# A change to a kernel

A Trainium2 kernel in raw Bass for eight cores. Each change is traced through the code before it is run; then its result is given, and at the end why.

## The inputs

From the reference program:

~~~python
D_MODEL = 1024
BATCH = 8
SEQ = 4096
DEPTH = 2
D_MIX = D_MODEL
D_A = D_MIX // 2
D_B = D_MIX - D_A
CHUNK = 128
H_A = 4
HD_A = D_A // H_A
H_B = 4
HD_B = D_B // H_B
CONV_W = 31
D_FF = 4 * D_MODEL
IN_COLS = 2 * D_A + 2 * D_B
EPS = 1e-6
def setup_inputs(seed: int = 0) -> dict:
    key = jax.random.key(seed)
    ks = jax.random.split(key, 20)
    f32 = jnp.float32
    nrm = lambda k, shape, scale: jax.random.normal(k, shape, f32) * scale
    return {
        "x": jax.random.normal(ks[0], (BATCH, SEQ, D_MODEL), f32),
        "norm1_g": 1.0 + nrm(ks[1], (DEPTH, D_MODEL), 0.05),
        "w_in": nrm(ks[2], (DEPTH, D_MODEL, IN_COLS), D_MODEL ** -0.5),
        "sgu_ln_g": 1.0 + nrm(ks[3], (DEPTH, D_A), 0.05),
        "sgu_ln_b": nrm(ks[4], (DEPTH, D_A), 0.02),
        "sgu_w": nrm(ks[5], (DEPTH, H_A, CHUNK, CHUNK), CHUNK ** -0.5),
        "sgu_b": 1.0 + nrm(ks[6], (DEPTH, H_A, CHUNK), 0.1),
        "conv_w": nrm(ks[7], (DEPTH, CONV_W, D_B), CONV_W ** -0.5),
        "conv_b": nrm(ks[8], (DEPTH, D_B), 0.02),
        "conv_ln_g": 1.0 + nrm(ks[9], (DEPTH, D_B), 0.05),
        "conv_ln_b": nrm(ks[10], (DEPTH, D_B), 0.02),
        "w_out": nrm(ks[11], (DEPTH, D_MIX, D_MODEL), D_MIX ** -0.5),
        "norm2_g": 1.0 + nrm(ks[12], (DEPTH, D_MODEL), 0.05),
        "w_ff1": nrm(ks[13], (DEPTH, D_MODEL, D_FF), D_MODEL ** -0.5),
        "w_ff2": nrm(ks[14], (DEPTH, D_FF, D_MODEL), D_FF ** -0.5),
        "final_g": 1.0 + nrm(ks[15], (D_MODEL,), 0.05),
    }
~~~

## The kernel

This version passes the check below. Parts that the changes do not touch are left out, as marked.

~~~python
import numpy as np
from contextlib import ExitStack
import concourse.bass as bass
import concourse.mybir as mybir
from concourse.bass_utils import run_bass_kernel_spmd
F32 = mybir.dt.float32
BF16 = mybir.dt.bfloat16
AF = mybir.ActivationFunctionType
ALU = mybir.AluOpType
AX = mybir.AxisListType
D = 1024
T = 4096
TB = 1024
# ... lines 14 to 18 left out
PH = 4
NM = TB // PH
NQ = (KW - 1 + PH - 1) // PH + 1
HALO = NQ - 1
NS = NQ * PH
O_G1, O_G2, O_GF, O_SLG, O_SLB, O_CB, O_CG, O_CBE = 0, 16, 32, 40, 48, 56, 88, 120
NPV = 152
T_WS, T_BIAS, T_TAP = 0, 1024, 2048
NPT = 2048 + 32 * NS
LI = 2
SLOTS = 8
FILLS = [("wi", 2), ("wi", 3), ("wi", 1), ("wi", 0)] + [("tap", g) for g in range(4)] + [("wo", 0), ("wo", 1)]
# ... lines 31 to 40 left out
def slot_of(i, *fill):
    return (i * NFILL + FILL_NO[fill]) % SLOTS
def done_with(i, fill):
    kind = fill[0]
    if kind == "wi":
        return {2: ("proj", i, 1, 3), 3: ("proj", i, 1, 3), 1: ("v", i, 7), 0: ("u", i, 3, 1)}[fill[1]]
    if kind == "tap":
        return ("conv", i, fill[1])
    if kind == "wo":
        return ("wout", i, 1, 4 * fill[1] + 3)
    if kind == "w1":
        return ("ff1", i, fill[1], 1, 4 * fill[2] + 3)
    return ("ff2", i, fill[1], 1, 4 * fill[2] + 3)
def slot_before(i, *fill):
    n = i * NFILL + FILL_NO[fill] - SLOTS
    return done_with(n // NFILL, FILLS[n % NFILL]) if n >= 0 else None
def following(na, nb):
    out = [[] for _ in range(na)]
    ia = ib = 0
    while ia < na or ib < nb:
        if ib >= nb or (ia < na and ia * nb <= ib * na):
# ... lines 62 to 66 left out
class Counts:
    def __init__(self, nc, stack, known):
        self.nc, self.stack, self.known = nc, stack, known
        self.handle, self.value, self.now = {}, {}, {}
    def sem(self, kind):
        if kind not in self.handle:
            self.handle[kind] = self.stack.enter_context(self.nc.semaphore("s_" + kind))
        return self.handle[kind]
    def tick(self, kind, *key, by=1):
        self.value[kind] = self.value.get(kind, 0) + by
        self.now[(kind,) + key] = self.value[kind]
        return self.sem(kind), by
    def dma(self, kind, *key):
        return self.tick(kind, *key, by=16)
# ... lines 81 to 83 left out
    def wait_ge(self, kind, *key):
        v = self.counts.known.get((kind,) + key)
        if v is None:
            assert not self.counts.known, (kind,) + key
            return
        if self.seen.get(kind, 0) < v:
            self.engine.wait_ge(self.counts.sem(kind), v)
            self.seen[kind] = v
def build_once(known):
    nc = bass.Bass("TRN2", target_bir_lowering=False)
    xT = nc.dram_tensor("xT", [D, T], F32, kind="ExternalInput").ap()
    w_in = nc.dram_tensor("w_in", [2 * D, 2048], F32, kind="ExternalInput").ap()
# ... lines 96 to 98 left out
    pv_d = nc.dram_tensor("pv", [128, NPV], F32, kind="ExternalInput").ap()
    pt_d = nc.dram_tensor("pt", [128, NPT], F32, kind="ExternalInput").ap()
# ... lines 101 to 106 left out
    C = Counts(nc, st, known)
# ... lines 108 to 110 left out
    H = sb("H", [128, 8, TB], BF16)
    MIX = sb("MIX", [128, 8, TB], BF16)
    U = sb("U", [128, 4, TB], BF16)
    VN = sb("VN", [128, 8, 512], BF16)
    Fb = sb("F", [128, 2, 8, 512], BF16)
    GP = sb("GP", [128, 4, PH, HALO + NM], BF16)
# ... lines 117 to 122 left out
    W = sb("W", [128, SLOTS, 8, 512], BF16)
    TP8 = sb("TP8", [128, 32, 128], BF16)
    NSF = sb("NSF", [128, 512], F32)
    PV = sb("PV", [128, NPV], F32)
    TAPS = sb("TAPS", [128, 32, NS], BF16)
    MASK = sb("MASK", [128, 32], BF16)
    WM = sb("WM", [128, 8, 128], BF16)
    ADD = sb("ADD", [128, 8, 128], F32)
    ONESB = sb("ONESB", [128, 128], BF16)
    SEL = sb("SEL", [128, 128], BF16)
    ONESJ = sb("ONESJ", [128, 128], BF16)
    NEGJ = sb("NEGJ", [128, 128], BF16)
    CBS = sb("CBS", [128, 8], F32)
# ... lines 136 to 143 left out
    def bank(b, n=1):
        return PSA[:, b * 512:(b + n) * 512]
# ... lines 146 to 150 left out
    PT = F_f32[:, 0:NPT]
    NJF = F_f32[:, NPT:NPT + 128]
# ... lines 153 to 156 left out
    def tsl(tt):
        return slice(tt * 512, (tt + 1) * 512)
# ... lines 159 to 162 left out
    def mixv(kc, tt):
        return MIX[:, kc, :].rearrange("p (j m) -> p j m", j=PH)[:, :, tt * 128:(tt + 1) * 128]
    def pvc(off, i):
        return PV[:, off + i: off + i + 1]
    def xs(dc, tt):
        return X[:, dc, tsl(tt)]
# ... lines 169 to 172 left out
    def tapflat(slot):
        return W[:, slot, :, :].rearrange("p a b -> p (a b)")
    def mean_ap(gi):
        return RT[:, gi // 2, (gi % 2) * NM:(gi % 2 + 1) * NM]
    relu_slots = [SIG[:, 0, :], SIG[:, 1, :], RT[:, 0, :], RT[:, 1, :]]
    NL = LI * NB
    def place(i):
        return i // LI, i % LI
    def is_last(i):
        return i % LI == LI - 1
    def has_more(i):
# ... lines 184 to 190 stand in the diff
    def expand(parts):
        return [(n, k) for n, c in parts for k in range(c)]
    def tensor_program():
        pe, on = nc.tensor, Waits(nc.tensor, C)
        emptied = {}
        turn = {"banks": [0, 1, 2, 3, 4, 5], "k": 0}
        def set_banks(banks):
# ... lines 198 to 202 left out
        def claim(b, *by):
            if b in emptied:
                on.wait_ge(*emptied[b])
            emptied[b] = by
        def weights_in(i, *fill):
            if i == 0 and fill[0] == "wi" and fill[1] >= 2:
                return
            if fill[0] == "tap":
                if i >= LI:
                    on.wait_ge("tapld%d" % fill[1], i)
                return
            on.wait_ge("w%d" % slot_of(i, *fill), i, fill)
        def norm_sum(i, n, tt, buf):
            b = 6 + tt
            claim(b, "ln", i, n, tt)
            for dc in range(8):
                on.wait_ge("sq", i, n, tt, dc)
                mm = pe.matmul(bank(b), lhsT=ONESB[:], rhs=sqbuf(buf, dc), start=(dc == 0), stop=(dc == 7))
            mm.then_inc(*C.tick("ss", i, n, tt))
        def gated(i, tt, gi):
            sv, sg = slot_of(i, "wi", 2), slot_of(i, "wi", 3)
            weights_in(i, "wi", 2)
# ... lines 225 to 245 stand in the diff
            b = V_BANK[tc]
            claim(b, "gv", i, tc)
            for dc in range(8):
                on.wait_ge("h", i, "n1", tc // 4, dc)
                mm = pe.matmul(bank(b), lhsT=H[:, dc, tc * 128:(tc + 1) * 128], rhs=W[:, s, dc, :],
                               start=(dc == 0), stop=(dc == 7))
            mm.then_inc(*C.tick("v", i, tc))
        def u_mm(i, cc, tt):
            s = slot_of(i, "wi", 0)
            weights_in(i, "wi", 0)
            b = U_BANK[cc][tt]
            claim(b, "ug", i, cc, tt)
            for dc in range(8):
                mm = pe.matmul(bank(b), lhsT=W[:, s, dc, cc * 128:(cc + 1) * 128], rhs=H[:, dc, tsl(tt)],
                               start=(dc == 0), stop=(dc == 7))
            mm.then_inc(*C.tick("u", i, cc, tt))
        def conv_mm(i, gi):
            l = i % LI
            tapf = tapflat(slot_of(i, "tap", gi))
# ... lines 265 to 268 left out
            for a in range(PH):
                b = b0 + a // 2
                if a % 2 == 0:
                    claim(b, "evac", i, gi)
                if i < LI:
                    on.wait_ge("taps", i, gi, a)
                    on.wait_ge("tap8", i, gi)
                o = bank(b)[:, (a % 2) * NM:(a % 2 + 1) * NM]
                for q in range(NQ):
                    lhs = tapf[:, (a * 8 + q) * 128:(a * 8 + q + 1) * 128] if q < 8 else TP8[:, (l * 4 + gi) * 4 + a, :]
                    mm = pe.matmul(o, lhsT=lhs, rhs=GP[:, gi, a, HALO - q:HALO - q + NM],
                                   start=(q == 0), stop=(q == NQ - 1))
            mm.then_inc(*C.tick("conv", i, gi))
        def conv_mean(i, gi):
            b = MEAN_BANK[gi]
            claim(b, "cmean", i, gi)
            on.wait_ge("csum", i, gi)
            pe.matmul(bank(b)[:, 0:NM], lhsT=NEGJ[:], rhs=CS[:, gi % 2, :], start=True,
                      stop=True).then_inc(*C.tick("mean", i, gi))
        def conv_var(i, pair):
            b = VAR_BANK[pair]
            claim(b, "cln", i, pair)
            for k in range(2):
                on.wait_ge("csq", i, 2 * pair + k)
                for a in range(PH):
                    mm = pe.matmul(bank(b)[:, k * NM:(k + 1) * NM], lhsT=ONESJ[:],
                                   rhs=SQ[:, k, a * NM:(a + 1) * NM], start=(a == 0), stop=(a == PH - 1))
            mm.then_inc(*C.tick("var", i, pair))
        def sgu_mm(i, h, cg):
            l = i % LI
            b = SGU_BANK[h][cg]
            claim(b, "sgu1", i, h, cg)
            for k in range(4):
                tc = cg * 4 + k
                on.wait_ge("vn", i, tc)
                mm = pe.matmul(bank(b)[:, k * 128:(k + 1) * 128], lhsT=VN[:, tc, h * 128:(h + 1) * 128],
                               rhs=WM[:, l * 4 + h, :], start=True, stop=True)
            mm.then_inc(*C.tick("sgu", i, h, cg))
        def wout_mm(i, tt, dco, b, kcs):
            s = slot_of(i, "wo", dco // 4)
            weights_in(i, "wo", dco // 4)
            for kc in kcs:
                if kc < 4:
                    on.wait_ge("sgu2", i, kc, tt)
                else:
                    on.wait_ge("gather%d" % (kc - 4), i)
                mm = pe.matmul(bank(b), lhsT=W[:, s, kc, (dco % 4) * 128:(dco % 4 + 1) * 128], rhs=mixv(kc, tt),
                               start=(kc == 0), stop=(kc == 7))
            if kcs[-1] == 7:
                mm.then_inc(*C.tick("wout", i, tt, dco))
                wout_bank[(i, tt, dco)] = b
        def wout_whole(i, tt, dco):
            b = next_bank()
            claim(b, "xo", i, tt, dco)
            wout_mm(i, tt, dco, b, range(8))
        def ff1_mm(i, q, tt, hc):
            s = slot_of(i, "w1", q, hc // 4)
            weights_in(i, "w1", q, hc // 4)
            b = next_bank()
            claim(b, "f", i, q, tt, hc)
            ff1_bank[(i, q, tt, hc)] = b
            for dc in range(8):
                on.wait_ge("h", i, "n2", tt, dc)
                mm = pe.matmul(bank(b), lhsT=W[:, s, dc, (hc % 4) * 128:(hc % 4 + 1) * 128], rhs=H[:, dc, tsl(tt)],
                               start=(dc == 0), stop=(dc == 7))
            mm.then_inc(*C.tick("ff1", i, q, tt, hc))
        def ff2_mm(i, q, tt, dco):
            s = slot_of(i, "w2", q, dco // 4)
            weights_in(i, "w2", q, dco // 4)
            b = next_bank()
            claim(b, "xf", i, q, tt, dco)
            ff2_bank[(i, q, tt, dco)] = b
            for hc in range(8):
                on.wait_ge("f", i, q, tt, hc)
                mm = pe.matmul(bank(b), lhsT=W[:, s, hc, (dco % 4) * 128:(dco % 4 + 1) * 128], rhs=Fb[:, tt, hc, :],
                               start=(hc == 0), stop=(hc == 7))
            mm.then_inc(*C.tick("ff2", i, q, tt, dco))
        on.wait_ge("sel")
        claim(0, "jones")
        pe.matmul(bank(0)[:, 0:128], lhsT=SEL[:], rhs=SEL[:], start=True, stop=True).then_inc(*C.tick("selmm"))
        on.wait_ge("ones")
        norm_sum(0, "n1", 0, "u")
        for i in range(NL):
            more, last = has_more(i), is_last(i)
# ... lines 353 to 359 stand in the diff
                        norm_sum(i, "n1", 1, "u")
                    if carry[k][0] == "fs":
                        norm_sum(i - 1, "nf", 1, "v")
            for gi in range(4):
                gated(i, 1, gi)
# ... lines 365 to 376 stand in the diff
            v_mm(i, 0)
            conv_mm(i, 0)
            v_mm(i, 1)
            conv_mean(i, 0)
            conv_mm(i, 1)
            v_mm(i, 2)
# ... lines 383 to 402 left out
            for dco in range(7):
# ... lines 404 to 406 left out
                claim(OUT_BANK[dco], "xo", i, 0, dco)
# ... lines 408 to 413 left out
            norm_sum(i, "n2", 0, "v")
            for dco in range(1, 8):
                wout_whole(i, 1, dco)
            for q in range(3):
                for hc in range(8):
                    ff1_mm(i, q, 0, hc)
                    if q == 0 and hc == 0:
                        norm_sum(i, "n2", 1, "u")
                for hc in range(8):
                    ff1_mm(i, q, 1, hc)
                pre = expand([("sq", 8), ("ss", 1)]) if more and q == 2 else []
                fol = following(16, len(pre))
                for k in range(16):
                    ff2_mm(i, q, k // 8, k % 8)
                    for j in fol[k]:
                        if pre[j][0] == "ss":
                            norm_sum(i + 1, "n1", 0, "u")
# ... lines 431 to 436 left out
            for hc in range(8):
                ff1_mm(i, 3, 1, hc)
                for j in fol[hc]:
                    if side[j][0] == "fs":
                        norm_sum(i, "nf", 0, "v")
                    elif side[j][0] == "ss0":
                        norm_sum(i + 1, "n1", 0, "u")
                    elif side[j][0] == "ss1":
                        norm_sum(i + 1, "n1", 1, "u")
            for dco in range(8):
                ff2_mm(i, 3, 1, dco)
        norm_sum(NL - 1, "nf", 1, "v")
    def side_of(i):
        if not is_last(i):
            return expand([("ss0", 1), ("h0", 8)])
        return expand([("fs", 1), ("fx", 10)] + ([("sq1", 8), ("ss1", 1)] if has_more(i) else []))
    def scalar_program():
        act, on = nc.scalar, Waits(nc.scalar, C)
        def square(i, n, tt, dc, src, buf):
# ... lines 456 to 468 stand in the diff
                        on.wait_ge("ss", i, "n2" if tt == 0 else "nf", 0)
# ... lines 470 to 479 stand in the diff
            on.wait_ge("ss", i, n, tt)
            if free is not None:
                on.wait_ge(*free)
            act.activation(out=ns, in_=bank(6 + tt), func=AF.Ln, bias=EPSC[:], scale=1.0 / D).then_inc(*C.tick("ln", i, n, tt))
            on.wait_ge("ln", i, n, tt)
            act.activation(out=ns, in_=ns, func=AF.Exp, scale=-0.5).then_inc(*C.tick("rstd", i, n, tt))
        def rstd1(i, tt):
            rstd(i, "n1", tt, NSD[:, tt, :], ("h", i - 1, "n2", tt, 7) if i else None)
# ... lines 488 to 492 left out
        def tanh(i, tt, gi):
            on.wait_ge("proj", i, tt, gi)
            if tt == 0 and gi < 2 and i > 0:
                on.wait_ge("f", i - 1, 3, 1, 7)
            elif tt or gi >= 2:
                on.wait_ge("glu", i, *((tt, gi - 2) if gi >= 2 else (0, gi + 2)))
            act.activation(out=SIG[:, gi % 2, :], in_=bank(proj_banks.get((i, tt, gi), (0, 0))[1]), func=AF.Sigmoid
                           ).then_inc(*C.tick("tanh", i, tt, gi))
        def v_gelu(i, tc):
            on.wait_ge("v", i, tc)
            if i == 0:
                on.wait_ge("add")
                on.wait_ge("wm")
                on.wait_ge("tapcast")
            elif tc == 0:
                on.wait_ge("ff2", i - 1, 3, 1, 7)
            act.activation(out=gv(tc), in_=bank(V_BANK[tc]), func=AF.Gelu).then_inc(*C.tick("gv", i, tc))
        def u_gelu(i, cc, tt):
            on.wait_ge("u", i, cc, tt)
            if cc == 0:
                on.wait_ge("ss", i, "n1", 1)
            act.activation(out=U[:, cc, tsl(tt)], in_=bank(U_BANK[cc][tt]),
                           func=AF.Gelu).then_inc(*C.tick("ug", i, cc, tt))
        def conv_mean(i, gi):
# ... lines 517 to 519 left out
            act.activation(out=mean_ap(gi), in_=bank(MEAN_BANK[gi])[:, 0:NM],
                           func=AF.Identity).then_inc(*C.tick("cmean", i, gi))
        def conv_sq(i, gi):
# ... lines 523 to 525 left out
            elif i > 0:
                on.wait_ge("sgu2", i - 1, 3, 1)
            act.activation(out=SQ[:, gi % 2, :], in_=cc_buf(gi), func=AF.Square).then_inc(*C.tick("csq", i, gi))
        def ln_conv(i, p):
# ... lines 530 to 532 left out
            act.activation(out=RT[:, p, :], in_=bank(VAR_BANK[p]), func=AF.Ln, bias=EPSC[:],
# ... lines 534 to 555 left out
        def relu(i, q, tt, hc):
# ... lines 557 to 559 left out
                p = k - 4
                on.wait_ge("f", i, p // 16, (p // 8) % 2, p % 8)
            elif k < 2:
                on.wait_ge("silu", i, 2)
            else:
                on.wait_ge("cnorm", i, 3)
            act.activation(out=relu_slots[k % 4], in_=bank(ff1_bank.get((i, q, tt, hc), 0)),
# ... lines 567 to 587 stand in the diff
            for gi in range(4):
                tanh(i, 1, gi)
            warm(AF.Gelu)
            v_gelu(i, 0)
            v_gelu(i, 1)
            conv_mean(i, 0)
            conv_sq(i, 0)
# ... lines 595 to 624 left out
            for dco in range(8):
                square(i, "n2", 0, dco, xs, "v")
            square(i, "n2", 1, 0, xs, "u")
            n2_rstd(i, 0)
            for dco in range(1, 8):
                square(i, "n2", 1, dco, xs, "u")
            for q in range(3):
# ... lines 632 to 637 left out
                if more and q == 2:
                    for dc in range(8):
                        square(i + 1, "n1", 0, dc, ms, "u")
                    rstd(i + 1, "n1", 0, NSD[:, 0, :], ("h", i, "n2", 0, 7))
            for hc in range(8):
                relu(i, 3, 0, hc)
            for dco in range(8):
                if last:
                    square(i, "nf", 0, dco, xs, "v")
                else:
                    square(i + 1, "n1", 0, dco, xs, "u")
            side = side_of(i)
            fol = following(8, len(side))
            for hc in range(8):
                relu(i, 3, 1, hc)
                for j in fol[hc]:
                    what, dc = side[j]
                    if what == "fs":
                        rstdf(i, 0)
                    elif what == "sq1":
                        square(i + 1, "n1", 1, dc, ms, "u")
                    elif what == "ss0":
                        rstd1(i + 1, 0)
                    elif what == "ss1":
                        rstd1(i + 1, 1)
            for dco in range(8):
                if last:
                    square(i, "nf", 1, dco, xs, "v")
                else:
                    square(i + 1, "n1", 1, dco, xs, "u")
        rstdf(NL - 1, 1)
    def vector_program():
        dve, on = nc.vector, Waits(nc.vector, C)
        def norm_h(i, n, tt, dc, src):
            l = i % LI
            on.wait_ge("pv", 0)
            on.wait_ge("rstd", i, n, tt)
            if n == "n2":
                on.wait_ge("u", i, 3, tt)
            elif i > 0:
                on.wait_ge("ff1", i - 1, 3, tt, 7)
            if src is ms:
                on.wait_ge("xm%d" % dc, i, tt)
            ho, ns, xa = H[:, dc, tsl(tt)], NSD[:, tt, :], src(dc, tt)
            dve.scalar_tensor_tensor(out=ho, in0=xa, scalar=pvc(O_G1 if n == "n1" else O_G2, l * 8 + dc), in1=ns,
                                     op0=ALU.mult, op1=ALU.mult).then_inc(*C.tick("h", i, n, tt, dc))
        def final_x(i, tt, dc):
# ... lines 685 to 687 left out
            dve.scalar_tensor_tensor(out=xs(dc, tt), in0=xs(dc, tt), scalar=pvc(O_GF, dc), in1=NSF[:], op0=ALU.mult,
# ... lines 689 to 692 left out
        def gate(i, tt, gi):
            on.wait_ge("tanh", i, tt, gi)
            if i and not is_last(i):
                on.wait_ge("h", i, "n1", 1, 7)
            if i and is_last(i):
                on.wait_ge("wout", i - 1, 1, 7)
            dve.tensor_tensor(out=phases(mixv(4 + gi, tt)), in0=chunks(SIG[:, gi % 2, :]),
                              in1=chunks(bank(proj_banks.get((i, tt, gi), (0, 0))[0])), op=ALU.mult).then_inc(*C.tick("glu", i, tt, gi))
        def taps(i, k):
            l, gi, a = i % LI, k // 5, k % 5 - 1
            if a < 0:
                lg = l * 16 + gi * 4
                on.wait_ge("mask")
                on.wait_ge("tapcast")
                dve.tensor_tensor(out=TP8[:, lg:lg + 4, :].rearrange("p g (c s) -> p g c s", c=32),
                                  in0=TAPS[:, lg:lg + 4, 32:36].unsqueeze(2).to_broadcast([128, 4, 32, 4]),
                                  in1=MASK[:].unsqueeze(1).unsqueeze(3).to_broadcast([128, 4, 32, 4]),
                                  op=ALU.mult).then_inc(*C.tick("tap8", i, gi))
                return
            before = slot_before(i, "tap", gi)
            if before is not None:
                on.wait_ge(*before)
                n = i * NFILL + FILL_NO[("tap", gi)] - SLOTS
                on.wait_ge("ws%d" % slot_of(i, "tap", gi), n)
            lg = l * 4 + gi
            out = tapflat(slot_of(i, "tap", gi))[:, a * 1024:(a + 1) * 1024].rearrange("p (q c s) -> p q c s", c=32, s=PH)
            dve.tensor_tensor(out=out, in0=TAPS[:, lg * 4 + a, 0:32].rearrange("p (q s) -> p q s", s=PH).unsqueeze(2)
                              .to_broadcast([128, 8, 32, PH]),
# ... lines 721 to 727 stand in the diff
                            in_=PT[:, T_TAP:T_TAP + 32 * NS]).then_inc(*C.tick("tapcast"))
            dve.tensor_reduce(out=CBS[:], in_=PV[:, O_CB:O_CB + 32].rearrange("p (g a) -> p g a", a=PH), op=ALU.add,
# ... lines 730 to 742 stand in the diff
        def conv_red(i, gi):
            l, b0 = i % LI, 4 + 2 * (gi % 2)
            on.wait_ge("conv", i, gi)
            if gi >= 2:
                on.wait_ge("mean", i, gi - 2)
            elif i > 0:
                on.wait_ge("mean", i - 1, gi + 2)
            dve.tensor_reduce(out=CS[:, gi % 2, :], in_=bank(b0, 2).rearrange("p (a m) -> p m a", a=PH), op=ALU.add,
                              axis=AX.X).then_inc(*C.tick("csum", i, gi))
            dve.tensor_copy(out=TAIL[:, l, gi], in_=GP[:, gi, :, NM:NM + HALO]).then_inc(*C.tick("tail", i, gi))
        def conv_evac(i, gi):
            l, b0 = i % LI, 4 + 2 * (gi % 2)
            on.wait_ge("cmean", i, gi)
            if i == 0:
                on.wait_ge("cbc")
            elif gi == 0:
                on.wait_ge("wout", i - 1, 1, 7)
                if not is_last(i):
                    on.wait_ge("h", i, "n1", 1, 7)
            if gi == 2:
                on.wait_ge("glu", i, 1, 3)
            if gi == 3:
                on.wait_ge("h", i, "n1", 1, 7)
            cc = cc_buf(gi)
            for a in range(PH):
                k = (l * 4 + gi) * 4 + a
                e = dve.scalar_tensor_tensor(out=cc[:, a * NM:(a + 1) * NM],
                                             in0=bank(b0 + a // 2)[:, (a % 2) * NM:(a % 2 + 1) * NM],
                                             scalar=CBC[:, k:k + 1], in1=mean_ap(gi), op0=ALU.add, op1=ALU.add)
            e.then_inc(*C.tick("evac", i, gi))
        def conv_norm(i, gi):
# ... lines 774 to 776 left out
            rs = mean_ap(gi).unsqueeze(1).to_broadcast([128, PH, NM])
            dve.tensor_tensor(out=c3, in0=c3, in1=rs, op=ALU.mult).then_inc(*C.tick("cnorm", i, gi))
        def v_stat(i, tc):
            on.wait_ge("gv", i, tc)
            if i > 0:
                on.wait_ge("vln", i - 1, tc // 4)
            dve.bn_stats(out=ST[:, tc, :], in_=gv(tc)).then_inc(*C.tick("vst", i, tc))
            on.wait_ge("vst", i, tc)
# ... lines 785 to 793 stand in the diff
        def sgu(i, h, cg):
            l = i % LI
            k = (cg * 4 + h) % 2
            on.wait_ge("sgu", i, h, cg)
            on.wait_ge("add")
            on.wait_ge("var", i, 1)
# ... lines 800 to 803 left out
            dve.scalar_tensor_tensor(out=tmp.rearrange("p (i t) -> p i t", i=4),
                                     in0=bank(SGU_BANK[h][cg]).rearrange("p (i t) -> p i t", i=4),
                                     scalar=pvc(O_SLG, l * 4 + h),
                                     in1=ADD[:, l * 4 + h, :].unsqueeze(1).to_broadcast([128, 4, 128]),
                                     op0=ALU.mult, op1=ALU.add).then_inc(*C.tick("sgu1", i, h, cg))
            on.wait_ge("sgu1", i, h, cg)
            on.wait_ge("ug", i, h, cg)
            on.wait_ge("silu", i, 1)
            dve.tensor_tensor(out=phases(mixv(h, cg)), in0=chunks(tmp), in1=chunks(U[:, h, tsl(cg)]),
                              op=ALU.mult).then_inc(*C.tick("sgu2", i, h, cg))
# ... lines 814 to 820 stand in the diff
                              in0=bank(wout_bank.get((i, tt, dco), 0)).rearrange("p (j c m) -> p c j m", j=PH, c=4),
                              op=ALU.add).then_inc(*C.tick("xo", i, tt, dco))
        def ff1_mul(i, q, tt, hc):
            on.wait_ge("relu", i, q, tt, hc)
            if q:
                on.wait_ge("ff2", i, q - 1, tt, 7)
            else:
                on.wait_ge("vn", i, 7)
            dve.tensor_tensor(out=Fb[:, tt, hc, :], in0=bank(ff1_bank.get((i, q, tt, hc), 0)),
                              in1=relu_slots[(q * 16 + tt * 8 + hc) % 4], op=ALU.mult).then_inc(*C.tick("f", i, q, tt, hc))
        def ff2_add(i, q, tt, dco):
# ... lines 832 to 837 left out
            dve.tensor_tensor(out=xs(dco, tt), in0=bank(ff2_bank.get((i, q, tt, dco), 0)), in1=xs(dco, tt),
                              op=ALU.add).then_inc(*C.tick("xf", i, q, tt, dco))
        dve.memset(ONESB[:], 1.0).then_inc(*C.tick("ones"))
        dve.memset(EPSC[:], EPS).then_inc(*C.tick("eps"))
        on.wait_ge("selmm")
        for t, v in ((ONESJ[:], 1.0), (NEGJ[:], -1.0 / 128)):
# ... lines 844 to 849 stand in the diff
            on.wait_ge("tailzero")
            for gi in range(4):
                if i > 0:
                    on.wait_ge("conv", i - 1, gi)
                    on.wait_ge("gout%d" % gi, i - 1)
                if i >= LI:
                    on.wait_ge("tail", i - LI, gi)
            dve.tensor_copy(out=GP[:, :, :, 0:HALO], in_=TAIL[:, l]).then_inc(*C.tick("halo", i))
            carry = expand(carry_of(i))
# ... lines 859 to 885 stand in the diff
            v_stat(i, 1)
            conv_red(i, 1)
            conv_evac(i, 1)
            v_stat(i, 2)
            conv_red(i, 2)
            v_stat(i, 3)
# ... lines 892 to 913 left out
            for dco in range(1, 6):
                wout_add(i, 1, dco)
                if dco >= 2:
                    norm_h(i, "n2", 0, 2 * dco - 4, xs)
                    norm_h(i, "n2", 0, 2 * dco - 3, xs)
            wout_add(i, 1, 6)
            wout_add(i, 1, 7)
            for q in range(3):
                fol = following(8, 9)
                for hc in range(8):
                    ff1_mul(i, q, 0, hc)
                    if q == 0:
                        for k in fol[hc]:
                            if k:
                                norm_h(i, "n2", 1, k - 1, xs)
# ... lines 929 to 934 left out
            for dco in range(8):
                ff2_add(i, 3, 0, dco)
                if more:
                    norm_h(i + 1, "n1", 0, dco, ms)
            side = side_of(i)
            fol = following(8, len(side))
            for hc in range(8):
                ff1_mul(i, 3, 1, hc)
                for j in fol[hc]:
                    what, k = side[j]
                    if what == "fx":
                        final_step(i, 0, k)
                    elif what == "h0":
                        norm_h(i + 1, "n1", 0, k, xs)
            for dco in range(8):
                ff2_add(i, 3, 1, dco)
                if more:
                    norm_h(i + 1, "n1", 1, dco, ms)
        for k in range(10):
            final_step(NL - 1, 1, k)
    def pool_program():
        gp, on = nc.gpsimd, Waits(nc.gpsimd, C)
        src_of = {
            "wi": lambda l, f: w_in[l * D:(l + 1) * D, f[1] * 512:(f[1] + 1) * 512],
# ... lines 959 to 962 left out
        def consts():
            gp.memset(MASK[:], 1.0).then_inc(*C.tick("mz", 0))
            on.wait_ge("mz", 0)
            gp.affine_select(out=MASK[:], in_=MASK[:], pattern=[[-PH, 32]], compare_op=ALU.is_ge, fill=0.0, base=0,
                             channel_multiplier=1).then_inc(*C.tick("mz", 1))
            on.wait_ge("mz", 1)
            gp.affine_select(out=MASK[:], in_=MASK[:], pattern=[[PH, 32]], compare_op=ALU.is_ge, fill=0.0, base=PH - 1,
                             channel_multiplier=-1).then_inc(*C.tick("mask"))
            gp.memset(TAIL[:], 0.0).then_inc(*C.tick("tailzero"))
            on.wait_ge("pt", 0)
            on.wait_ge("mask")
            on.wait_ge("tailzero")
            for j in range(PH):
# ... lines 976 to 978 left out
                w = gp.affine_select(out=WM[rows].rearrange("p a (j m) -> p a j m", j=PH),
                                     in_=PT[rows, T_WS:T_WS + 1024].rearrange("p (a j m) -> p a j m", a=8, j=PH),
                                     pattern=[[0, 8], [1, PH], [PH, 32]], compare_op=ALU.is_ge, fill=0.0, base=-j,
                                     channel_multiplier=-PH)
                w.then_inc(*(C.tick("wmq", j) if j < PH - 1 else C.tick("wm")))
        gp.memset(SEL[:], 0.0).then_inc(*C.tick("sz"))
        on.wait_ge("sz")
        gp.affine_select(out=SEL[:].rearrange("p (c j) -> p c j", j=PH), in_=SEL[:].rearrange("p (c j) -> p c j", j=PH),
                         pattern=[[0, 32], [1, PH]], compare_op=ALU.not_equal, fill=1.0, base=0,
                         channel_multiplier=-1).then_inc(*C.tick("sel"))
        for i in range(NL):
            l = i % LI
            for fill in FILLS:
                if fill[0] == "tap":
# ... lines 993 to 1008 stand in the diff
                    on.wait_ge(*before)
                if fill == ("wo", 0):
                    on.wait_ge("spread3", i)
                elif fill == ("w1", 0, 1):
                    on.wait_ge("gather3", i)
                n = i * NFILL + FILL_NO[fill] - SLOTS
                if 0 <= n < LI * NFILL and FILLS[n % NFILL][0] != "tap":
                    on.wait_ge("ws%d" % s, n)
                if i >= LI:
                    on.wait_ge("ws%d" % slot_of(l, *fill), l * NFILL + FILL_NO[fill])
                    gp.dma_start(out=tapflat(s), in_=wbd[l, FILL_NO[fill]]).then_inc(*C.dma("w%d" % s, i, fill))
                    continue
                gp.dma_start(out=W[:, s, :, :], in_=src).then_inc(*C.dma("w%d" % s, i, fill))
                if i == 0 and fill == ("wi", 0):
                    consts()
    def sync_program():
        sp, on = nc.sync, Waits(nc.sync, C)
        def x_load(i, tt, dc):
            nb = i // LI
# ... lines 1028 to 1034 stand in the diff
            if tt == 0:
                on.wait_ge("wout", i - 1, 1, 7)
            else:
                on.wait_ge("h", i, "n1", 0, dc)
            sp.dma_start(out=ms(dc, tt), in_=xT[dc * 128:(dc + 1) * 128, t0:t0 + 512]).then_inc(*C.dma("xm%d" % dc, i, tt))
        def spread_out(i, gi):
            on.wait_ge("glu", i, 1, gi)
            sp.dma_start(out=spd[gi].rearrange("a (c j) m -> (a c) (j m)", j=PH),
                         in_=MIX[:, 4 + gi, :]).then_inc(*C.dma("sout%d" % gi, i))
        def spread_in(i, gi):
# ... lines 1045 to 1048 left out
            sp.dma_start(out=GP[:, gi, :, HALO:HALO + NM],
                         in_=spd[gi].rearrange("a p m -> p a m")).then_inc(*C.dma("spread%d" % gi, i))
        def gather_out(i, gi):
            on.wait_ge("silu", i, gi)
            sp.dma_start(out=gad[gi].rearrange("a p m -> p a m"),
                         in_=GP[:, gi, :, HALO:HALO + NM]).then_inc(*C.dma("gout%d" % gi, i))
        def gather_in(i, gi):
            on.wait_ge("gout%d" % gi, i)
            sp.dma_start(out=MIX[:, 4 + gi, :],
                         in_=gad[gi].rearrange("a (c j) m -> (a c) (j m)", j=PH)).then_inc(*C.dma("gather%d" % gi, i))
# ... lines 1059 to 1066 stand in the diff
        def out_store(i, tt, hf):
            nb = i // LI
            c0 = nb * TB + tt * 512
# ... lines 1070 to 1081 stand in the diff
                for gi in range(4):
                    on.wait_ge(*slot_before(i, "tap", gi))
                    on.wait_ge("tapst%d" % gi, i % LI)
                    s = slot_of(i, "tap", gi)
                    sp.dma_start(out=tapflat(s), in_=tapd[(i % LI) * 4 + gi]).then_inc(*C.dma("tapld%d" % gi, i))
            if i >= LI and i % LI == 0:
                for hf in range(2):
                    out_store(i - 1, 1, hf)
                for dc in range(8):
                    x_load(i, 0, dc)
            for gi in range(4):
# ... lines 1093 to 1095 left out
                if i < LI:
                    on.wait_ge("taps", i, gi, PH - 1)
                    sp.dma_start(out=tapd[(i % LI) * 4 + gi],
                                 in_=tapflat(slot_of(i, "tap", gi))).then_inc(*C.dma("tapst%d" % gi, i))
# ... lines 1100 to 1103 left out
            if i < LI:
                for cg in (2, 3, 1, 0):
                    keep(i, "wi", cg)
# ... lines 1107 to 1131 left out
            if is_last(i):
                for hf in range(2):
                    out_store(i, 0, hf)
        for hf in range(2):
            out_store(NL - 1, 1, hf)
        for tt in range(2):
            for hf in range(2):
                on.wait_ge("out%d%d" % (tt, hf), NL - 1)
    proj_banks, wout_bank, ff1_bank, ff2_bank = {}, {}, {}, {}
# ... lines 1141 to 1147 left out
    return nc, C.now
# ... lines 1149 to 1152 left out
def prep_shared(inp):
    f = lambda a: np.ascontiguousarray(np.asarray(a, dtype=np.float32))
    pv = np.zeros((128, NPV), np.float32)
    pv[:, O_G1:O_G1 + 16] = f(inp["norm1_g"]).reshape(2, 8, 128).transpose(2, 0, 1).reshape(128, 16)
    pv[:, O_G2:O_G2 + 16] = f(inp["norm2_g"]).reshape(2, 8, 128).transpose(2, 0, 1).reshape(128, 16)
    pv[:, O_GF:O_GF + 8] = f(inp["final_g"]).reshape(8, 128).T
    pv[:, O_SLG:O_SLG + 8] = f(inp["sgu_ln_g"]).reshape(8, 128).T
    pv[:, O_SLB:O_SLB + 8] = f(inp["sgu_ln_b"]).reshape(8, 128).T
    def phase(a):
        return np.repeat(f(a).reshape(32, 32).T, PH, axis=0)
    pv[:, O_CB:O_CB + 32] = phase(inp["conv_b"])
    pv[:, O_CG:O_CG + 32] = phase(inp["conv_ln_g"])
    pv[:, O_CBE:O_CBE + 32] = phase(inp["conv_ln_b"])
    pt = np.zeros((128, NPT), np.float32)
    order = np.arange(128).reshape(32, PH).T.reshape(128)
    pt[:, T_WS:T_WS + 1024] = f(inp["sgu_w"])[:, :, order][:, :, :, order].transpose(3, 0, 1, 2).reshape(128, 1024)
    pt[:, T_BIAS:T_BIAS + 1024] = np.broadcast_to(f(inp["sgu_b"])[:, :, order].reshape(1, 1024), (128, 1024))
# ... lines 1170 to 1173 left out
    pt[:, T_TAP:] = tp.reshape(128, 32 * NS)
    return {
        "w_in": f(inp["w_in"]).reshape(2 * D, 2048),
# ... lines 1177 to 1179 left out
        "pv": pv,
        "pt": pt,
    }
_CACHE = {}
def kernel(**inputs):
# ... lines 1185 to 1191 left out
    for b in range(B):
        m = dict(shared)
        m["xT"] = np.ascontiguousarray(x[b].reshape(T // 128, 32, PH, D).transpose(3, 0, 2, 1).reshape(D, T))
        in_maps.append(m)
    res = run_bass_kernel_spmd(nc, in_maps, core_ids=list(range(B)))
# ... lines 1197 to 1201 left out
~~~

## The check

Each version is built for the chip and then run in the instruction-level simulator with its race detector on. The run must end, and the outputs must be finite and agree with the reference within bounds. A version can fail by a data race, a semaphore race, a deadlock, NaN or inf, wrong values, a read of memory that it has not written, or a refusal by the build. The simulator fills memory that was never written with NaN and refuses most reads of bytes that still belong to an earlier tile. The race detector takes semaphore waits and drains, with what follows from them, as order. Queue order serves between TensorE's matmuls and transposes, except in the row-tile case below; on another engine it does not order a compute instruction's write after an earlier compute instruction's read, whatever the distance. It also counts as data races, when nothing orders them, two engines on one PSUM bank and 32-partition quadrant, reads included; two matmuls from different row tiles of one tiling mode into one bank and quadrant; and two Pool instructions in which different Q7 cores both read or both write the same 16 partitions, the cores being counted from each operand's start partition. A wait on an engine's compute instruction covers its earlier compute instructions. Most reads of SBUF or PSUM bytes last written under another tensor's name are refused, padding included.

## Change 1, to the kernel above

~~~diff
--- before.py
+++ after.py
@@ -184,7 +184,7 @@
         return is_last(i) and i + 1 < NL
     def carry_of(i):
         if i == 0:
-            return [("sq1", 8), ("ss1", 1), ("h1", 8)]
+            return []
         if i % LI:
             return [("ss1", 1), ("h1", 8)]
         return [("fs", 1), ("fx", 10), ("xr", 8)]
@@ -225,21 +225,32 @@
             weights_in(i, "wi", 3)
             bv = next_bank()
             claim(bv, "glu", i, tt, gi)
-            if i == 0:
-                on.wait_ge("wq%d" % gi, i, 2)
             for dc in range(8):
                 on.wait_ge("h", i, "n1", tt, dc)
                 pe.matmul(bank(bv), lhsT=W[:, sv, dc, gi * 128:(gi + 1) * 128], rhs=H[:, dc, tsl(tt)],
                           start=(dc == 0), stop=(dc == 7))
             bg = next_bank()
             claim(bg, "tanh", i, tt, gi)
-            if i == 0:
-                on.wait_ge("wq%d" % gi, i, 3)
             for dc in range(8):
                 mm = pe.matmul(bank(bg), lhsT=W[:, sg, dc, gi * 128:(gi + 1) * 128], rhs=H[:, dc, tsl(tt)],
                                start=(dc == 0), stop=(dc == 7))
             mm.then_inc(*C.tick("proj", i, tt, gi))
             proj_banks[(i, tt, gi)] = (bv, bg)
+        def gated_first(tt):
+            sv, sg = slot_of(0, "wi", 2), slot_of(0, "wi", 3)
+            for gi in range(4):
+                proj_banks[(0, tt, gi)] = (2 * gi, 2 * gi + 1)
+                claim(2 * gi, "glu", 0, tt, gi)
+                claim(2 * gi + 1, "tanh", 0, tt, gi)
+            for dc in range(8):
+                on.wait_ge("wk%d" % dc, 0)
+                on.wait_ge("h", 0, "n1", tt, dc)
+                for gi in range(4):
+                    for b, s in ((2 * gi, sv), (2 * gi + 1, sg)):
+                        mm = pe.matmul(bank(b), lhsT=W[:, s, dc, gi * 128:(gi + 1) * 128], rhs=H[:, dc, tsl(tt)],
+                                       start=(dc == 0), stop=(dc == 7))
+                    if dc == 7:
+                        mm.then_inc(*C.tick("proj", 0, tt, gi))
         def v_mm(i, tc):
             s = slot_of(i, "wi", 1)
             weights_in(i, "wi", 1)
@@ -353,7 +364,10 @@
             set_banks([0, 1, 2, 3, 4, 5])
             carry = expand(carry_of(i))
             fol = following(4, len(carry))
-            for gi in range(4):
+            if i == 0:
+                gated_first(0)
+                norm_sum(0, "n1", 1, "v")
+            for gi in range(4 if i else 0):
                 gated(i, 0, gi)
                 for k in fol[gi]:
                     if carry[k][0] == "ss1":
@@ -365,12 +379,12 @@
             if i == 0:
                 on.wait_ge("cbs")
                 on.wait_ge("njf")
-                claim(5, "cbc")
-                pe.matmul(bank(5)[:, 0:8], lhsT=NJF, rhs=CBS[:], start=True, stop=True).then_inc(*C.tick("cbm"))
+                claim(2, "cbc")
+                pe.matmul(bank(2)[:, 0:8], lhsT=NJF, rhs=CBS[:], start=True, stop=True).then_inc(*C.tick("cbm"))
                 on.wait_ge("wm")
                 for hf in range(2):
-                    claim(4 - hf, "add")
-                    pe.matmul(bank(4 - hf), lhsT=ONESB[:], rhs=WM[:, hf * 4:hf * 4 + 4, :].rearrange("p a t -> p (a t)"),
+                    claim(6 + hf, "add")
+                    pe.matmul(bank(6 + hf), lhsT=ONESB[:], rhs=WM[:, hf * 4:hf * 4 + 4, :].rearrange("p a t -> p (a t)"),
                               start=True, stop=True).then_inc(*C.tick("wsum", hf))
             if i < LI:
                 on.wait_ge("jones")
@@ -456,13 +470,15 @@
             if src is ms:
                 on.wait_ge("xm%d" % dc, i, tt)
             elif i == 0 and n == "n1":
-                on.wait_ge("x%d" % dc, 0, tt)
+                on.wait_ge("x%d%d" % (tt, dc), 0)
             elif n == "n2":
                 on.wait_ge("xo", i, tt, dc)
             else:
                 on.wait_ge("xf", i if n == "nf" else i - 1, 3, tt, dc)
             if dc == 0:
-                if buf == "v":
+                if i == 0 and n == "n1":
+                    pass
+                elif buf == "v":
                     if n == "n2":
                         on.wait_ge("sgu", i, 3, 1)
                     else:
@@ -470,10 +486,8 @@
                 else:
                     if n == "n2":
                         on.wait_ge("sgu2", i, 3, 1)
-                    elif i > 0:
+                    else:
                         on.wait_ge("ss", *((i - 1, "n2", 1) if tt == 0 else (i, "n1", 0)))
-                    elif tt == 1:
-                        on.wait_ge("ss", i, "n1", 0)
             act.activation(out=sqbuf(buf, dc), in_=src(dc, tt), func=AF.Square).then_inc(*C.tick("sq", i, n, tt, dc))
         def rstd(i, n, tt, ns, free=None):
             on.wait_ge("eps")
@@ -567,21 +581,22 @@
                            func=AF.Relu).then_inc(*C.tick("relu", i, q, tt, hc))
         def n2_rstd(i, tt):
             rstd(i, "n2", tt, NSD[:, tt, :], ("silu", i, 3))
-        on.wait_ge("pv", 0)
         for dc in range(8):
             square(0, "n1", 0, dc, xs, "u")
         rstd1(0, 0)
+        for dc in range(8):
+            square(0, "n1", 1, dc, xs, "v")
         for i in range(NL):
             more, last = has_more(i), is_last(i)
             carry = expand(carry_of(i))
             fol = following(4, len(carry))
             for gi in range(4):
                 tanh(i, 0, gi)
+                if i == 0 and gi == 3:
+                    rstd1(0, 1)
                 for k in fol[gi]:
                     what, dc = carry[k]
-                    if what == "sq1":
-                        square(i, "n1", 1, dc, xs, "u")
-                    elif what == "ss1":
+                    if what == "ss1":
                         rstd1(i, 1)
                     elif what == "fs":
                         rstdf(i - 1, 1)
@@ -721,7 +736,9 @@
                               in1=MASK[:].unsqueeze(1).unsqueeze(3).to_broadcast([128, 8, 32, PH]),
                               op=ALU.mult).then_inc(*C.tick("taps", i, gi, a))
         def cast_taps():
-            on.wait_ge("pt", 0)
+            on.wait_ge("pv", 0)
+            on.wait_ge("jones")
+            on.wait_ge("ptap", 0)
             dve.tensor_scalar(out=NJF, in0=ONESJ[:], scalar1=-1.0 / 128, scalar2=None,
                               op0=ALU.mult).then_inc(*C.tick("njf"))
             dve.tensor_copy(out=TAPS[:].rearrange("p a s -> p (a s)"),
@@ -730,13 +747,14 @@
                               axis=AX.X).then_inc(*C.tick("cbs"))
         def late_consts():
             on.wait_ge("cbm")
+            on.wait_ge("pt", 0)
             dve.tensor_tensor(out=CBC[:].rearrange("p (g a) -> p g a", a=PH),
                               in0=PV[:, O_CB:O_CB + 32].rearrange("p (g a) -> p g a", a=PH),
-                              in1=bank(5)[:, 0:8].unsqueeze(2).to_broadcast([128, 8, PH]),
+                              in1=bank(2)[:, 0:8].unsqueeze(2).to_broadcast([128, 8, PH]),
                               op=ALU.add).then_inc(*C.tick("cbc"))
             on.wait_ge("wsum", 1)
             for lh in range(8):
-                o = dve.scalar_tensor_tensor(out=ADD[:, lh, :], in0=bank(4 - lh // 4)[:, (lh % 4) * 128:(lh % 4 + 1) * 128],
+                o = dve.scalar_tensor_tensor(out=ADD[:, lh, :], in0=bank(6 + lh // 4)[:, (lh % 4) * 128:(lh % 4 + 1) * 128],
                                              scalar=pvc(O_SLB, lh), in1=PT[:, T_BIAS + lh * 128:T_BIAS + (lh + 1) * 128],
                                              op0=ALU.mult, op1=ALU.add)
             o.then_inc(*C.tick("add"))
@@ -785,9 +803,11 @@
             dve.bn_aggr(out=MV[:, tc, :], in_=ST[:, tc, :]).then_inc(*C.tick("vstat", i, tc))
         def v_norm(i, tc):
             on.wait_ge("vrstd", i, tc // 4)
-            if i > 0 and is_last(i - 1):
+            if i == 0:
+                on.wait_ge("ss", 0, "n1", 1)
+            elif is_last(i - 1):
                 on.wait_ge("ss", i - 1, "nf", 1)
-            elif i > 0:
+            else:
                 on.wait_ge("ss", i - 1, "n2", 0)
             dve.tensor_scalar(out=VN[:, tc, :], in0=gv(tc), scalar1=MV[:, tc, 0:1], scalar2=RV[:, tc:tc + 1],
                               op0=ALU.subtract, op1=ALU.mult).then_inc(*C.tick("vn", i, tc))
@@ -814,7 +834,7 @@
         def wout_add(i, tt, dco):
             on.wait_ge("wout", i, tt, dco)
             if i % LI == 0:
-                on.wait_ge("x%d" % dco, i, tt)
+                on.wait_ge("x%d%d" % (tt, dco), i)
             else:
                 on.wait_ge("sq", i, "n1", tt, dco)
             dve.tensor_tensor(out=chunks(xs(dco, tt)), in1=chunks(xs(dco, tt)),
@@ -844,6 +864,9 @@
             dve.tensor_scalar(out=t, in0=bank(0)[:, 0:128], scalar1=v, scalar2=None, op0=ALU.mult).then_inc(*C.tick("jones"))
         for dc in range(8):
             norm_h(0, "n1", 0, dc, xs)
+        cast_taps()
+        for k in range(10):
+            taps(0, k)
         for i in range(NL):
             nb, l = place(i)
             more, last = has_more(i), is_last(i)
@@ -859,27 +882,27 @@
             fol = following(4, len(carry))
             for gi in range(4):
                 gate(i, 0, gi)
+                if i == 0 and gi == 3:
+                    for dc in range(8):
+                        norm_h(0, "n1", 1, dc, xs)
                 for k in fol[gi]:
                     what, dc = carry[k]
                     if what == "h1":
                         norm_h(i, "n1", 1, dc, xs)
                     elif what == "fx":
                         final_step(i - 1, 1, dc)
-            extra = list(range(20)) if nb == 0 else []
-            if i == 0:
-                extra = [-1] + extra + [-2]
+            extra = list(range(20 if i else 0)) if nb == 0 else []
             fol = following(11, len(extra))
             stage = [0, -1, 1, -1, -1, 2, -1, -1, 3, -1, -1]
             for k in range(11):
                 if stage[k] >= 0:
                     gate(i, 1, stage[k])
                 for j in fol[k]:
-                    if extra[j] == -1:
-                        cast_taps()
-                    elif extra[j] == -2:
-                        late_consts()
-                    else:
-                        taps(i, extra[j])
+                    taps(i, extra[j])
+            if i == 0:
+                late_consts()
+                for k in range(10, 20):
+                    taps(0, k)
             conv_red(i, 0)
             v_stat(i, 0)
             conv_evac(i, 0)
@@ -993,16 +1016,12 @@
                     continue
                 s = slot_of(i, *fill)
                 src = src_of[fill[0]](l, fill).rearrange("(kc p) c -> p kc c", p=128)
+                if i == 0 and fill == ("wi", 2):
+                    for kc in range(8):
+                        gp.dma_start(out=W[:, s:s + 2, kc, :],
+                                     in_=w_in[kc * 128:(kc + 1) * 128, 1024:2048].rearrange("p (a c) -> p a c", a=2)).then_inc(*C.dma("wk%d" % kc, 0))
+                    on.wait_ge("x17", 0)
                 if i == 0 and fill[0] == "wi" and fill[1] >= 2:
-                    if fill[1] == 2:
-                        continue
-                    for q in range(4):
-                        for c2 in (3, 2):
-                            src = src_of["wi"](0, ("wi", c2)).rearrange("(kc p) c -> p kc c", p=128)
-                            gp.dma_start(out=W[:, slot_of(0, "wi", c2), :, q * 128:(q + 1) * 128],
-                                         in_=src[:, :, q * 128:(q + 1) * 128]).then_inc(*C.dma("wq%d" % q, 0, c2))
-                            if c2 == 3:
-                                C.now[("wq%d" % q, 0, 3)] = 32
                     continue
                 before = slot_before(i, *fill)
                 if before is not None:
@@ -1028,7 +1047,7 @@
             if i > 0:
                 on.wait_ge("out%d%d" % (tt, dc // 4), i - 1)
             t0 = nb * TB + tt * 512
-            sp.dma_start(out=xs(dc, tt), in_=xT[dc * 128:(dc + 1) * 128, t0:t0 + 512]).then_inc(*C.dma("x%d" % dc, i, tt))
+            sp.dma_start(out=xs(dc, tt), in_=xT[dc * 128:(dc + 1) * 128, t0:t0 + 512]).then_inc(*C.dma("x%d%d" % (tt, dc), i))
         def x_ahead(i, tt, dc):
             nb = i // LI
             t0 = nb * TB + tt * 512
@@ -1059,8 +1078,8 @@
         def keep(i, *fill):
             n, s = i * NFILL + FILL_NO[fill], slot_of(i, *fill)
             if i == 0 and fill[0] == "wi" and fill[1] >= 2:
-                for q in range(4):
-                    on.wait_ge("wq%d" % q, 0, fill[1])
+                for kc in range(8):
+                    on.wait_ge("wk%d" % kc, 0)
             else:
                 on.wait_ge("w%d" % s, i, fill)
             sp.dma_start(out=wbd[i, FILL_NO[fill]], in_=tapflat(s)).then_inc(*C.dma("ws%d" % s, n))
@@ -1070,12 +1089,14 @@
             on.wait_ge("fin", i, tt, hf * 4 + 3)
             dst = outT.rearrange("(dc p) t -> p dc t", p=128)[:, hf * 4:hf * 4 + 4, c0:c0 + 512]
             sp.dma_start(out=dst, in_=X[:, hf * 4:hf * 4 + 4, tsl(tt)]).then_inc(*C.dma("out%d%d" % (tt, hf), i))
+        sp.dma_start(out=PV[:], in_=pv_d).then_inc(*C.dma("pv", 0))
         for dc in range(8):
             x_load(0, 0, dc)
-        sp.dma_start(out=PV[:], in_=pv_d).then_inc(*C.dma("pv", 0))
+        sp.dma_start(out=PT[:, T_TAP:], in_=pt_d[:, T_TAP:]).then_inc(*C.dma("ptap", 0))
+        on.wait_ge("wk4", 0)
         for dc in range(8):
             x_load(0, 1, dc)
-        sp.dma_start(out=PT, in_=pt_d).then_inc(*C.dma("pt", 0))
+        sp.dma_start(out=PT[:, 0:T_TAP], in_=pt_d[:, 0:T_TAP]).then_inc(*C.dma("pt", 0))
         for i in range(NL):
             more = has_more(i)
             if i >= LI:
~~~

### Trace

1. Hunks in order.
- `carry_of(0)` becomes empty.
- `gated` loses its `wq` waits; new `gated_first(0)` opens eight groups in banks 0..7, waiting on `wk0..wk7` and `h`.
- PE start for i=0: `gated_first(0)`, then `norm_sum(0,"n1",1,"v")`; the `cbm` matmul moves from bank 5 to 2, the `wsum` pair from 4,3 to 6,7.
- ACT `square`: x semaphores become `x{tt}{dc}`, the buffer waits go for i=0 n1, and the tt=1 squares use "v". ACT loses its `pv` wait. `rstd1(0,1)` follows `tanh(0,0,3)`.
- DVE `cast_taps` waits `pv`, `jones`, `ptap`; `late_consts` waits `pt` and reads banks 2, 6, 7; `v_norm(0)` waits `ss`; `wout_add` waits the new x names. `cast_taps` and taps 0..9 precede the loop; `norm_h(0,n1,1)` follows gate 3; taps 10..19 follow `late_consts`.
- Pool loads w_in in eight `wk` pieces, then waits `x17`. SP loads PV first, splits PT, waits `wk4`; `keep` waits all `wk`.

2. Do the `wk` pieces land where the matmuls read? `FILLS` starts with wi 2, wi 3, so their slots are 0 and 1. `W[:, s:s+2, kc, :]` with s=0 is [128,2,512]; the source columns 1024:2048 split as a=2, c=512: columns 1024..1535 to slot 0 and 1536..2047 to slot 1. That is wi 2 and wi 3 for rows kc*128 of layer 0. The cast from fp32 to bf16 is issued from GpSimd, where the Trainium skill allows casting DMAs. Each `wk` has one DMA, value 16. PE waits `wk0` through `wk7` in turn, so the later `gated(0,1,*)`, whose `weights_in` returns early, comes after all of them on the same engine. `keep` waits all eight, right because each piece writes both slots.

3. PSUM in `gated_first`. Bank 0: `emptied[0]` is ("jones",), whose final value 2 covers both DVE reads of bank 0. Bank 6: `norm_sum(0,"n1",0)` set ("ln",0,n1,0), so the claim waits for ACT's Ln read. Bank 7 and 1..5 are new. Eight groups are open at once, but each in its own bank, so no `first_mm` clears another's bits. For each gi the `proj` increment sits on the sg matmul at dc=7, after the sv one; the Trainium skill states that matmuls complete in program order. `proj_banks` receives (2gi, 2gi+1), the banks ACT and DVE use.

4. After it: `norm_sum(0,"n1",1,"v")` claims bank 7, waiting `tanh` 0,0,3. Could this stall against ACT? ACT runs squares tt=0, rstd, squares tt=1, tanh 0..3, and only then waits `ss` for tt=1. Tanh 2 and 3 need glu 0 and 1, which DVE makes after taps. PE has already finished `gated_first`. No cycle between these three.

5. `gated(0,1,*)` then takes banks 0..5 through `next_bank`. The rotation reset is in left-out lines, but `claim` records the reader of whichever bank it gets. With a start at 0: gi 0 gets 0,1; gi 1 gets 2,3; gi 2 gets 4,5; gi 3 gets 0,1. Each needs glu or tanh of an earlier use, made on DVE and ACT without PE being further along. H for tt=1 is waited by `h`, written after gate(0,0,3) once `rstd` is done.

6. `claim(2,"cbc")` waits glu 0,1,1; `claim(6,"add")` waits glu 0,0,3; `claim(7,"add")` waits the tt=1 Ln. DVE reads bank 2 after `cbm` and banks 6, 7 after `wsum` 1, which covers `wsum` 0. hf 0 is bank 6 and lh 0..3 reads bank 6, so halves match. Next, `conv_mm(0,1)` claims 6 and 7 and waits `add`; DVE runs `late_consts` before `conv_red`, so `add` comes. Banks 4 and 5 for `conv_mm(0,0)` wait for the tt=1 glu and tanh. The values of `V_BANK` are left out, yet a claim on bank 2 would only wait `cbc`.

7. The startup cycle question. SP waits `wk4` before x tt=1; Pool issues all eight `wk` pieces before waiting `x17`. Pool's earlier work is the SEL memset and select. So SP advances, then Pool loads wi 1, wi 0 and runs `consts`. DVE taps before the loop wait `mask`, made there; `consts` next waits `pt`, which SP issues after its x loads with no further wait. `tailzero` precedes that wait. Nothing in this chain waits on DVE.

8. Taps 10..19 come after `late_consts`, while SP in i=0 waits `taps` for gi 2 before `tapst`. `late_consts` needs `cbm`, `pt`, `wsum`; these need gated(0,1), `njf`, `cbs`, `wm`, none of which needs SP's spread loop. For i=0 `slot_before` is None for tap fills (n = 4+g-8 < 0). Slots 4..7 have no earlier writer.

9. The PT split. `ptap` covers T_TAP onward, read only by `cast_taps`, which waits it. `pt` covers 0..2047: WM selects on Pool wait `pt`; the ADD read of T_BIAS waits `pt` in `late_consts`. NJF starts at NPT, outside both DMAs. `v_gelu(0,*)` still waits `add`, `wm`, `tapcast`, so a `gv` over these bytes follows the reads, `cbm` included.

10. Buffer "v" for tt=1. The n2 wait on `sgu` fits VN. Does the dropped `ss` wait matter? tt=0 used "u", and VN has no earlier user. VN's next writer, `v_norm(0)`, waits `ss` 0,n1,1, after PE's reads. For U, `u_gelu` at cc=0 waits `ss` tt=1, which is later on PE than tt=0.

11. ACT lost its `pv` wait. Is PV read there? The printed early activations use EPSC and constants. The conv gain activations are in left-out lines; the table layout suggests they read PV, after normalised conv data. DVE's first `norm_h` waits `pv`, and an ACT wait on any of DVE's later increments carries that order; ACT already waits `glu` from DVE in tanh(0,0,2). So every later ACT read is ordered.

12. X names. `x{tt}{dc}` has one DMA per i that is a multiple of LI. For i=0 the square waits it; `norm_h` follows through `ss` and `rstd`. For i a multiple of LI, `wout_add` waits (x{tt}{dco}, i). The `else` in `square` gives i>0 the old waits, and the `v_norm` branches for i>0 are unchanged. About thirteen more semaphores come in.

13. Forecast: every moved read and bank has a closing line. The riskiest access is `gated_first` using banks 6 and 7 across both norm sums, closed by `claim(2 * gi, "glu", ...)` waiting the Ln, and by `norm_sum`'s claim waiting tanh 0,0,3. A pass is expected, with left-out lines as the remaining risk.

Verdict before the run: it passes the check (chance of passing: 88 in 100).

### Result

The version passed the check.

## Why change 1 passed

A near version failed with a data race:

~~~text
RaceCondition: Single-core race (core 0)
READ(ONESJ) without proper synchronization with prior op WRITE(ONESJ) which is DVE instruction #3, but this READ is only synchronized with DVE instructions through #2.
Prior Instruction I-19118 : DVE TensorScalarPtr out=[dt.bfloat16@ONESJ_set:[[128, 128], [1, 128]]] in=[dt.float32@ps_set:[[4096, 128], [1, 128]], 1] op0=AluOpType.mult reverse0=False op1=AluOpType.bypass reverse1=False apply_transpose=False is_tensor_scalar_addr=False is_scalar_tensor_tensor=False is_tensor_tensor_scan=False negate_second_output=False  update:S[s_jones]++1
[cut]
~~~

From that version to this one:

~~~diff
--- before.py
+++ after.py
@@ -738,4 +738,5 @@
         def cast_taps():
             on.wait_ge("pv", 0)
+            on.wait_ge("jones")
             on.wait_ge("ptap", 0)
             dve.tensor_scalar(out=NJF, in0=ONESJ[:], scalar1=-1.0 / 128, scalar2=None,
~~~

The place most easily broken is `ONESJ`. `cast_taps` reads it on DVE in `dve.tensor_scalar(out=NJF, in0=ONESJ[:]`, and DVE itself writes it in the `jones` loop. The change calls `cast_taps()` before the main loop, directly after the eight `norm_h(0, "n1", 0, dc, xs)`.

Those `norm_h` calls wait on `rstd`. That reaches back through ACT's `on.wait_ge("eps")` and PE's `on.wait_ge("ones")`, which cover the first two DVE memsets and no more. This fits the message: the read is "only synchronized with DVE instructions through #2", while the `ONESJ` write is #3. The near version differs by the one missing line, `on.wait_ge("jones")`. With it DVE waits for value 2, so both writes of that loop are complete.

The deciding rule comes from the check and the message: DVE queue order does not order this read after the write. The Trainium skill ("VectorE: DVE Perf Modes") also says the drain after each op does not make a same-engine read-after-write safe, though it measured one intervening DVE op removing staleness, and here several intervene. The near version on a chip: not run.

In the kernel before the change `cast_taps` came after `gate(0, 1, 0)`. Eight earlier bank claims in `gated` over six banks likely included bank 0, whose `claim` waits `jones`, and `proj` and `tanh` carried that to DVE.

The trace in hindsight. The forecast was right. 

No step decided the `ONESJ` order. Step 1 lists the `jones` wait in `cast_taps`, step 3 uses `jones` for bank 0, and step 9 follows `NJF` and `PT` without asking who wrote `ONESJ`. The closing claim of step 13 is true, yet this read was not traced, and the riskiest access it names is another one.

The result settles the left-out doubts for the simulator: the bank rotation of step 5, `V_BANK` in step 6, the buffer aliases in steps 9 and 10, and the PV reads on ACT in step 11. Steps 5, 6, 9, 10 and 11 rested partly on those unprinted lines. Recounted: thirteen semaphores in step 12 is 8 + 4 + 1, and taps 10 to 19 are gi 2 and 3.

To carry over. To carry over: when a call is moved earlier on VectorE, list which waits used to lie between it and the same-engine write of each operand, and check that a wait that covers that write, directly or through other engines, here `jones`, or an explicit drain now stands before the read.
